# A change to a kernel

A Trainium2 kernel in Tile. Each change is traced through the code before it is run; then its result is given, and at the end why.

## The inputs

From the reference program:

~~~python
D_MODEL = 1024
BATCH = 1
SEQ = 256
DEPTH = 1
MOBA_HEADS = 8
MOBA_HEAD_DIM = 64
MOBA_WIDTH = MOBA_HEADS * MOBA_HEAD_DIM
MOBA_BLOCK = 256
MOBA_TOPK = 3
MOBA_Q_CHUNK = 16
ROPE_THETA = 10000.0
GLA_HEADS = 4
GLA_DK = D_MODEL // 4
GLA_DV = D_MODEL // 2
GLA_HEAD_K = GLA_DK // GLA_HEADS
GLA_HEAD_V = GLA_DV // GLA_HEADS
GLA_GATE_RANK = 16
GLA_GATE_NORM = 16.0
GLA_CHUNK = 64
N_BRANCH = 2
RMS_EPS = 1e-6
NEG_INF = -1e30
IN_SPLITS = (
    MOBA_WIDTH, MOBA_WIDTH, MOBA_WIDTH, MOBA_WIDTH,
    GLA_DK, GLA_DK, GLA_DV, GLA_DV,
    GLA_GATE_RANK,
    D_MODEL, D_MODEL,
)
N_IN = sum(IN_SPLITS)
kernel_name = "hybrid_moba_gla_gated_merge"
_drawn_inputs = setup_inputs
def setup_inputs(seed: int = 0) -> dict:
    key = jax.random.key(seed)
    ks = jax.random.split(key, 11)
    nrm = jax.random.normal
    return {
        "x": nrm(ks[0], (BATCH, SEQ, D_MODEL), jnp.float32),
        "norm_in_g": 1.0 + 0.01 * nrm(ks[1], (DEPTH, D_MODEL), jnp.float32),
        "w_in": nrm(ks[2], (DEPTH, D_MODEL, N_IN), jnp.float32) * D_MODEL ** -0.5,
        "b_merge": 0.01 * nrm(ks[3], (DEPTH, N_BRANCH, D_MODEL), jnp.float32),
        "w_gla_fg2": nrm(ks[4], (DEPTH, GLA_GATE_RANK, GLA_DK), jnp.float32) * GLA_GATE_RANK ** -0.5,
        "b_gla_fg": 0.1 * nrm(ks[5], (DEPTH, GLA_DK), jnp.float32),
        "gla_norm_g": 1.0 + 0.01 * nrm(ks[6], (DEPTH, GLA_HEAD_V), jnp.float32),
        "w_proj_a": nrm(ks[7], (DEPTH, MOBA_WIDTH, D_MODEL), jnp.float32) * MOBA_WIDTH ** -0.5,
        "w_proj_b": nrm(ks[8], (DEPTH, GLA_DV, D_MODEL), jnp.float32) * GLA_DV ** -0.5,
        "w_out": nrm(ks[9], (DEPTH, D_MODEL, D_MODEL), jnp.float32) * D_MODEL ** -0.5,
        "norm_f_g": 1.0 + 0.01 * nrm(ks[10], (D_MODEL,), jnp.float32),
    }
def setup_inputs(seed=0):
    import zlib
    import numpy as np
    out = dict(_drawn_inputs(seed))
    spreads = {}
    factors = {'norm_in_g': 8.0,
     'b_merge': 43.487,
     'b_gla_fg': 4.095,
     'gla_norm_g': 60.027,
     'norm_f_g': 34.052}
    for name, (base, spread) in spreads.items():
        noise = np.random.default_rng([zlib.crc32(name.encode()), seed]).standard_normal(out[name].shape)
        drawn = base * np.exp(spread * noise) if base else spread * noise
        out[name] = __import__('jax').numpy.asarray(drawn.astype(out[name].dtype))
    for name, factor in factors.items():
        out[name] = (out[name] * factor).astype(out[name].dtype)
    return out
~~~

## The kernel

This version passes the check below. Lines that stand in the diff are not repeated here, as marked.

~~~python
from contextlib import ExitStack
import numpy as np
import concourse.bass as bass
import concourse.tile as tile
from concourse import mybir
from concourse.masks import make_identity
# ... lines 7 to 12 stand in the diff
AX = mybir.AxisListType
PSUM = bass.MemoryType.PSUM
P = 128
S = 256
NT = S // P
D = 1024
KD = D // P
H = 8
DH = 64
HP = H // 2
GH = 4
GDV = 128
CH = 64
NC = S // CH
LEVELS = (32, 16, 8, 4, 2, 1)
NL = len(LEVELS)
EPS = 1e-6
NEG = -1e30
C_MQ, C_MK, C_MV, C_MG = 0, 512, 1024, 1536
C_GQ, C_GV, C_GG, C_FG, C_GA, C_GB = 2048, 2560, 3072, 3584, 3600, 4624
RANK = 16
def constants():
    half = DH // 2
    inv = (1.0 / (10000.0 ** (np.arange(half, dtype=np.float32) / np.float32(half)))).astype(np.float32)
    ang = np.arange(S, dtype=np.float32)[:, None] * inv[None, :]
    cos, sin = np.cos(ang).astype(np.float32), np.sin(ang).astype(np.float32)
    rope = np.concatenate([cos, cos, -sin, sin], axis=1)
    i = np.arange(P)
    causal = np.zeros((P, 2 * P), np.float32)
    causal[:, P:] = np.where(i[None, :] <= i[:, None], 0.0, NEG)
    t = np.arange(CH)
    w = np.zeros((CH, NL + 2, CH), np.float32)
    masks = np.zeros((CH, NL + 1, CH), np.int32)
    for n, step in enumerate(LEVELS):
        ref = (t // (2 * step)) * 2 * step + step - 1
        upper = t % (2 * step) >= step
        q = (t[:, None] > ref[None, :]) & (t[:, None] <= t[None, :])
        k = (t[:, None] > t[None, :]) & (t[:, None] <= ref[None, :])
        w[:, n] = np.where(upper[None, :], q, k)
        same = (t[:, None] // (2 * step)) == (t[None, :] // (2 * step))
        masks[:, n] = same & ~upper[:, None] & upper[None, :]
    w[:, NL] = t[:, None] <= t[None, :]
    w[:, NL + 1] = t[:, None] > t[None, :]
    masks[:, NL] = np.eye(CH)
    w = w.reshape(CH, -1)
    masks = masks.reshape(CH, -1)
    return {
        "rope": rope,
        "causal": causal,
        "sums": np.concatenate([w, w]),
        "masks": np.concatenate([masks, masks]),
    }
@with_exitstack
def layer(ctx, tc, x, norm_in_g, w_in, b_merge, w_fg2, b_fg, gla_g, w_pa, w_pb, w_out, norm_f_g,
# ... lines 67 to 212 stand in the diff
    KS = one.tile([P, 2, NC, CH], F32, name="KS")
    QP = one.tile([P, 2, NC, CH], F32, name="QP")
    K128 = one.tile([P, 2, P], F32, name="K128")
    Q128 = one.tile([P, 2, P], F32, name="Q128")
# ... lines 217 to 231 stand in the diff
        a = work.tile([P, NT, 256], F32, name="fa", tag="t512", bufs=4)
        g = work.tile([P, NT, 256], F32, name="fgg", tag="t512", bufs=4)
        nc.vector.tensor_scalar(g, fg, 0.0, None, op0=OP.min)
        nc.vector.scalar_tensor_tensor(a, g, 2.0, fg, op0=OP.mult, op1=OP.subtract)
        nc.scalar.activation(a, a, AF.Exp)
# ... lines 237 to 278 stand in the diff
            for l in ls:
                for g, (t, ct) in enumerate(order):
# ... lines 281 to 292 stand in the diff
                yield 1
        ready.add("levels")
# ... lines 295 to 316 stand in the diff
                    mm(oo, AT2[:, h % 2, h // 2, :], vals["GV"][:, 0, h * P:(h + 1) * P], start=True, stop=False)
                mm(oo, ATf[:, h % 2, t * 2 + h // 2, :], vals["GV"][:, t, h * P:(h + 1) * P], start=(t == 0), stop=True)
            sq = work.tile([P, 512], F32, name="sq", tag="t512", bufs=4)
            s4 = work.tile([P, 4], F32, name="s4")
            ob = work.tile([P, 512], F32, name="ob")
            nc.scalar.activation(sq, o, AF.Square)
            nc.vector.tensor_reduce(s4, sq.rearrange("p (h e) -> p h e", h=GH), axis=AX.X, op=OP.add)
            nc.vector.tensor_scalar(s4, s4, 1.0 / GDV, EPS, op0=OP.mult, op1=OP.add)
            nc.gpsimd.tensor_tensor(s4, s4, mhalf, op=OP.pow)
            for h in range(GH):
# ... lines 327 to 434 stand in the diff
            for t in range(NT):
                b = work.tile([P, 512], F32, name="rotb", tag="t512", bufs=4)
# ... lines 437 to 572 stand in the diff
            out_mm(t, n, 1)
            ns = slice(n * 512, (n + 1) * 512)
            nc.vector.tensor_add(y[:, t, ns], po[t, n], xt[:, t, ns])
            nc.scalar.activation(junk[:, ns], y[:, t, ns], AF.Square, accum_out=fss[:, t, n:n + 1])
        nc.vector.tensor_add(frs[:, t:t + 1], fss[:, t, 0:1], fss[:, t, 1:2])
        nc.vector.tensor_scalar(frs[:, t:t + 1], frs[:, t:t + 1], 1.0 / D, EPS, op0=OP.mult, op1=OP.add)
        nc.gpsimd.tensor_tensor(frs[:, t:t + 1], frs[:, t:t + 1], mhalf[:, :1], op=OP.pow)
        for n in range(2):
            ns = slice(n * 512, (n + 1) * 512)
            nc.vector.scalar_tensor_tensor(y[:, t, ns], y[:, t, ns], frs[:, t:t + 1], nfb[:, ns],
                                           op0=OP.mult, op1=OP.mult)
            nc.sync.dma_start(out[t * P:(t + 1) * P, ns], y[:, t, ns])
_INS = ["x", "norm_in_g", "w_in", "b_merge", "w_gla_fg2", "b_gla_fg", "gla_norm_g", "w_proj_a", "w_proj_b",
        "w_out", "norm_f_g"]
_ROWS = ("b_gla_fg", "gla_norm_g", "norm_f_g")
def kernel(**inputs):
    import concourse.bacc as _bacc
    from concourse.bass_utils import run_bass_kernel_spmd as _run
    nc = _bacc.Bacc("TRN2", target_bir_lowering=False, num_devices=1)
    arrays, args = {}, []
    def given(name, a):
        arrays[f"in_{name}_dram"] = a
        args.append(nc.dram_tensor(f"in_{name}_dram", a.shape, mybir.dt.from_np(a.dtype), kind="ExternalInput").ap())
    for name in _INS:
        a = np.ascontiguousarray(inputs[name])
        if name == "norm_f_g":
            a = a[None]
        elif name not in _ROWS:
            a = a[0]
        given(name, np.ascontiguousarray(a))
    for name, a in constants().items():
        given(name, np.ascontiguousarray(a))
    args.append(nc.dram_tensor("out_0_dram", (S, D), F32, kind="ExternalOutput").ap())
    with tile.TileContext(nc) as tc:
        layer(tc, *args)
    r = _run(nc, [arrays], core_ids=[0])
    return r.results[0]["out_0_dram"].reshape(1, S, D)
~~~

## The check

Each version is built for the chip and then run in the instruction-level simulator with its race detector on. The run must end, and the outputs must be finite and agree with the reference within bounds. A version can fail by a data race, a semaphore race, a deadlock, NaN or inf, wrong values, a read of memory that it has not written, or a refusal by the build. The simulator fills memory that was never written with NaN and refuses most reads of bytes that still belong to an earlier tile. Tile gives a tile its slot at its first write; tiles of one tag take their slots in the order in which the code first writes them, while other ready work may be reordered; a deadlock over slots is found when the kernel is built.

## Change 1, to the kernel above

~~~diff
--- before.py
+++ after.py
@@ -7,6 +7,7 @@
 from concourse._compat import with_exitstack
 F32 = mybir.dt.float32
 F32R = mybir.dt.float32r
+BF16 = mybir.dt.bfloat16
 I32 = mybir.dt.int32
 AF = mybir.ActivationFunctionType
 OP = mybir.AluOpType
@@ -67,146 +68,176 @@
           rope, causal, sums, masks, out):
     nc = tc.nc
     one = ctx.enter_context(tc.tile_pool(name="one", bufs=1))
-    ring = ctx.enter_context(tc.tile_pool(name="ring", bufs=3))
+    ring = ctx.enter_context(tc.tile_pool(name="ring", bufs=4))
     work = ctx.enter_context(tc.tile_pool(name="work", bufs=2))
     psum = ctx.enter_context(tc.tile_pool(name="psum", bufs=4, space=PSUM))
     ctx.enter_context(tc.manual_schedule())
-    mm = nc.tensor.matmul
+    clock = [0.0]
+    def mm(out, lhsT, rhs, start, stop):
+        nc.tensor.matmul(out, lhsT, rhs, start=start, stop=stop)
+        n = out.free_size() / 2400
+        clock[0] += n if rhs.dtype == F32R else 4 * n
+    def transpose(out, in_, identity):
+        nc.tensor.transpose(out, in_, identity)
+        clock[0] += 0.11
     def f32(ap):
         return ap.bitcast(F32)
-    def acc(name):
-        return psum.tile([P, 512], F32, name=name, tag="acc")
+    def flat(ap):
+        return ap.rearrange("p a b -> p (a b)")
+    def bank(name, tag="acc", bufs=4):
+        return psum.tile([P, 512], F32, name=name, tag=tag, bufs=bufs)
     def small(name):
-        return psum.tile([P, 512], F32, name=name, tag="small")
+        return bank(name, "small", 3)
+    chunks = []
+    groups = []
+    def group(kind, name, src, c0, n, nk, step=2):
+        ids = []
+        if kind == "F":
+            parts = [(c0 + p, 256, k0, 4) for p in range(0, n, 256) for k0 in range(0, nk, 4)]
+        else:
+            parts = [(c0, n, k0, step) for k0 in range(0, nk, step)]
+        for c, w, k0, k in parts:
+            ids.append(len(chunks))
+            chunks.append(dict(src=src, c0=c, n=w, k0=k0, nk=k))
+        groups.append(dict(kind=kind, name=name, ids=ids, nk=nk))
+    group("K", "mg", w_in, C_MG, 512, KD, 1)
+    group("G", "gg", w_in, C_GG, 528, KD)
+    group("F", "gqk", w_in, C_GQ, 512, KD)
+    group("T", "mq", w_in, C_MQ, 512, KD)
+    group("T", "mk", w_in, C_MK, 512, KD)
+    group("T", "mv", w_in, C_MV, 512, KD)
+    group("T", "gv", w_in, C_GV, 512, KD)
+    for n, c in (("ga", C_GA), ("gb", C_GB)):
+        for h in range(2):
+            group("F", f"{n}{h}", w_in, c + h * 512, 512, KD)
+    for h in range(2):
+        group("F", f"pa{h}", w_pa, h * 512, 512, 4)
+        group("F", f"pb{h}", w_pb, h * 512, 512, 4)
+    for h in range(2):
+        group("O", f"o{h}", w_out, h * 512, 512, KD)
+    WMAX = 1056
+    loaded = [0]
+    done = [0]
+    def load_to(n):
+        while loaded[0] < min(len(chunks), n):
+            c = chunks[loaded[0]]
+            size = c["nk"] * c["n"]
+            raw = ring.tile([P, WMAX], F32, name="raw", bufs=6)
+            c["raw"] = raw[:, :size]
+            nc.sync.dma_start(
+                c["raw"].rearrange("p (k n) -> p k n", n=c["n"]),
+                c["src"][c["k0"] * P:(c["k0"] + c["nk"]) * P, c["c0"]:c["c0"] + c["n"]].rearrange(
+                    "(k p) n -> p k n", p=P),
+            )
+            loaded[0] += 1
+    def split_to(n):
+        while done[0] < min(len(chunks), n):
+            c = chunks[done[0]]
+            size = c["nk"] * c["n"]
+            hi = ring.tile([P, WMAX], F32R, name="hi", bufs=4)
+            lo = ring.tile([P, WMAX], F32R, name="lo", bufs=4)
+            nc.scalar.copy(hi[:, :size], c["raw"])
+            nc.vector.tensor_sub(lo[:, :size], c["raw"], f32(hi[:, :size]))
+            c["hi"] = hi[:, :size].rearrange("p (k n) -> p k n", n=c["n"])
+            c["lo"] = lo[:, :size].rearrange("p (k n) -> p k n", n=c["n"])
+            done[0] += 1
+    def prefetch(i):
+        load_to(i + 5)
+        split_to(i + 3)
     xt = one.tile([P, NT, D], F32, name="xt")
-    for t in range(NT):
-        nc.sync.dma_start(xt[:, t, :], x[t * P:(t + 1) * P, :])
+    xr = x.rearrange("(t p) d -> p t d", p=P)
     vrow = one.tile([32, P], F32, name="vrow")
     nc.scalar.dma_start(vrow[0:8, :], norm_in_g.rearrange("(k p) -> k p", p=P))
+    nc.sync.dma_start(xt[:, :, :512], xr[:, :, :512])
     nc.scalar.dma_start(vrow[8:24, :], b_merge.rearrange("n (k p) -> (n k) p", p=P))
-    ident = one.tile([P, P], F32, name="ident")
-    make_identity(nc, ident)
-    mhalf = one.tile([P, 4], F32, name="mhalf")
-    nc.gpsimd.memset(mhalf, -0.5)
-    chunks = []
-    def chunk(src, c0, n, k0, nk, loads=None):
-        chunks.append(dict(src=src, c0=c0, n=n, k0=k0, nk=nk))
-        return len(chunks) - 1
-    groups = []
-    def group(kind, name, src, c0, n, nk, pieces, by="k"):
-        ids = []
-        if by == "k":
-            step = nk // pieces
-            for p in range(pieces):
-                ids.append(chunk(src, c0, n, p * step, step))
-        else:
-            for p in range(n // 256):
-                for k0 in range(0, nk, 4):
-                    ids.append(chunk(src, c0 + p * 256, 256, k0, 4))
-        groups.append(dict(kind=kind, name=name, ids=ids, nk=nk, n=n))
-    group("T", "gg", w_in, C_GG, 528, KD, 4)
-    group("F", "mg", w_in, C_MG, 512, KD, 4, "n")
-    group("T", "mq", w_in, C_MQ, 512, KD, 4)
-    group("T", "mk", w_in, C_MK, 512, KD, 4)
-    group("F", "gqk", w_in, C_GQ, 512, KD, 4, "n")
-    group("T", "mv", w_in, C_MV, 512, KD, 4)
-    group("T", "gv", w_in, C_GV, 512, KD, 4)
-    for n, c in (("ga", C_GA), ("gb", C_GB)):
-        for h in range(2):
-            group("F", f"{n}{h}", w_in, c + h * 512, 512, KD, 4, "n")
-    for h in range(2):
-        group("F", f"pa{h}", w_pa, h * 512, 512, 4, 2, "n")
-        group("F", f"pb{h}", w_pb, h * 512, 512, 4, 2, "n")
-    for h in range(2):
-        group("O", f"o{h}", w_out, h * 512, 512, KD, 4)
-    WMAX = 1056
-    def load(i):
-        c = chunks[i]
-        size = c["nk"] * c["n"]
-        raw = ring.tile([P, WMAX], F32, name="raw", bufs=6)
-        c["raw"] = raw[:, :size]
-        nc.sync.dma_start(
-            raw[:, :size].rearrange("p (k n) -> p k n", n=c["n"]),
-            c["src"][c["k0"] * P:(c["k0"] + c["nk"]) * P, c["c0"]:c["c0"] + c["n"]].rearrange(
-                "(k p) n -> p k n", p=P),
-        )
-    def split(i):
-        c = chunks[i]
-        size = c["nk"] * c["n"]
-        hi = ring.tile([P, WMAX], F32R, name="hi", bufs=4)
-        lo = ring.tile([P, WMAX], F32R, name="lo", bufs=4)
-        nc.scalar.copy(hi[:, :size], c["raw"])
-        nc.vector.tensor_sub(lo[:, :size], c["raw"], f32(hi[:, :size]))
-        c["hi"] = hi[:, :size].rearrange("p (k n) -> p k n", n=c["n"])
-        c["lo"] = lo[:, :size].rearrange("p (k n) -> p k n", n=c["n"])
-    loaded = [0]
-    done = [0]
-    def prefetch(i, ahead_load, ahead_split):
-        while loaded[0] < min(len(chunks), i + 1 + ahead_load):
-            load(loaded[0])
-            loaded[0] += 1
-        while done[0] < min(len(chunks), i + 1 + ahead_split):
-            split(done[0])
-            done[0] += 1
-    for i in range(4):
-        load(i)
-    loaded[0] = 4
+    load_to(2)
+    nc.sync.dma_start(xt[:, :, 512:], xr[:, :, 512:])
+    load_to(6)
     ropet = one.tile([P, NT, 4, 32], F32, name="ropet")
     causalt = one.tile([P, 2 * P], F32, name="causalt")
-    sumsf = one.tile([P, 512], F32, name="sumsf")
+    sumsf = work.tile([P, 512], F32, name="sumsf", tag="t512", bufs=4)
     masksb = one.tile([P, NL + 1, CH], I32, name="masksb")
     fgw = one.tile([32, 256], F32, name="fgw")
     ggb = one.tile([P, GDV], F32, name="ggb")
     nfb = one.tile([P, D], F32, name="nfb")
-    nc.scalar.dma_start(fgw[0:RANK, :], w_fg2)
-    nc.scalar.dma_start(fgw[RANK:RANK + 1, :], b_fg)
-    nc.scalar.dma_start(sumsf, sums)
-    nc.scalar.dma_start(ggb, gla_g.to_broadcast([P, GDV]))
-    nc.scalar.dma_start(ropet.rearrange("p t a b -> p t (a b)"), rope.rearrange("(t p) c -> p t c", p=P))
-    nc.scalar.dma_start(causalt, causal)
-    nc.scalar.dma_start(masksb.rearrange("p a b -> p (a b)"), masks)
-    nc.scalar.dma_start(nfb, norm_f_g.to_broadcast([P, D]))
-    ss = one.tile([P, NT], F32, name="ss")
-    rs = one.tile([P, NT], F32, name="rs")
-    xs = one.tile([P, NT, D], F32, name="xs", tag="m0")
+    small_loads = [
+        (ropet.rearrange("p t a b -> p t (a b)"), rope.rearrange("(t p) c -> p t c", p=P)),
+        (ggb, gla_g.to_broadcast([P, GDV])),
+        (fgw[0:RANK, :], w_fg2),
+        (fgw[RANK:RANK + 1, :], b_fg),
+        (sumsf, sums),
+        (flat(masksb), masks),
+        (causalt, causal),
+        (nfb, norm_f_g.to_broadcast([P, D])),
+    ]
+    zero = one.tile([P, 512], BF16, name="zero")
+    nc.vector.memset(zero, 0.0)
+    ones = one.tile([P, P], F32, name="ones")
+    nc.vector.memset(ones, 1.0)
+    mhalf = one.tile([P, 4], F32, name="mhalf")
+    nc.vector.memset(mhalf, -0.5)
+    start = one.tile([P, 1], F32, name="start")
+    nc.scalar.activation(start, mhalf[:, :1], AF.Sigmoid)
+    ident = one.tile([P, P], F32, name="ident")
+    make_identity(nc, ident)
+    idle = small("idle")
+    for _ in range(8):
+        nc.tensor.matmul(idle, zero[:, :P], zero, start=True, stop=True)
     xh = one.tile([P, KD, S], F32R, name="xh", tag="xh")
     xl = one.tile([P, KD, S], F32R, name="xl", tag="xl")
     vecs = one.tile([P, 24], F32, name="vecs")
-    vp = acc("vp")
-    nc.tensor.transpose(vp[:, :24], vrow[:24, :], ident[:24, :24])
+    vp = bank("vp")
+    transpose(vp[:, :24], vrow[:24, :], ident[:24, :24])
     nc.vector.tensor_copy(vecs, vp[:, :24])
-    xp = [small(f"xp{k}") for k in range(4)]
-    for t in range(NT):
-        nc.scalar.activation(xs[:, t, :], xt[:, t, :], AF.Square, accum_out=ss[:, t:t + 1])
-        nc.vector.tensor_scalar(rs[:, t:t + 1], ss[:, t:t + 1], 1.0 / D, EPS, op0=OP.mult, op1=OP.add)
-        nc.gpsimd.tensor_tensor(rs[:, t:t + 1], rs[:, t:t + 1], mhalf[:, :1], op=OP.pow)
-        nc.vector.tensor_scalar(xs[:, t, :], xt[:, t, :], rs[:, t:t + 1], None, op0=OP.mult)
-        for k in range(KD):
-            nc.tensor.transpose(xp[k // 2][:, (k % 2) * S + t * P:(k % 2) * S + t * P + P],
-                                xs[:, t, k * P:(k + 1) * P], ident)
-    for k in range(KD):
-        src = xp[k // 2][:, (k % 2) * S:(k % 2) * S + S]
-        nc.scalar.activation(xh[:, k, :], src, AF.Copy, scale=vecs[:, k:k + 1])
-        nc.vector.scalar_tensor_tensor(xl[:, k, :], src, vecs[:, k:k + 1], f32(xh[:, k, :]),
-                                       op0=OP.mult, op1=OP.subtract)
-        if k == 1:
-            prefetch(0, 3, 0)
-        if k == 3:
-            prefetch(1, 3, 0)
+    def x_part(half):
+        for q in range(2 * half, 2 * half + 2):
+            xp = bank(f"xp{q}").rearrange("p (k s) -> p k s", s=S)
+            for kk in range(2):
+                for t in range(NT):
+                    k = 2 * q + kk
+                    transpose(xp[:, kk, t * P:(t + 1) * P], xt[:, t, k * P:(k + 1) * P], ident)
+            for kk in range(2):
+                k = 2 * q + kk
+                nc.scalar.activation(xh[:, k, :], xp[:, kk, :], AF.Copy, scale=vecs[:, k:k + 1])
+                nc.vector.scalar_tensor_tensor(xl[:, k, :], xp[:, kk, :], vecs[:, k:k + 1], f32(xh[:, k, :]),
+                                               op0=OP.mult, op1=OP.subtract)
+            if half == 0:
+                split_to(q + 1)
+    ss = one.tile([P, NT, 2], F32, name="ss")
+    rs = one.tile([P, NT], F32, name="rs")
+    rB = one.tile([P, S], F32, name="rB")
+    junk = one.tile([P, D], F32, name="junk", tag="m0")
+    def squares(half):
+        cs = slice(half * 512, half * 512 + 512)
+        for t in range(NT):
+            nc.scalar.activation(junk[:, :512], xt[:, t, cs], AF.Square, accum_out=ss[:, t, half:half + 1])
+    def rms():
+        nc.vector.tensor_add(rs, ss[:, :, 0], ss[:, :, 1])
+        nc.vector.tensor_scalar(rs, rs, 1.0 / D, EPS, op0=OP.mult, op1=OP.add)
+        nc.gpsimd.tensor_tensor(rs, rs, mhalf[:, :NT], op=OP.pow)
+    def rms_rows():
+        r = bank("r")
+        for t in range(NT):
+            diag = work.tile([P, P], F32, name="diag")
+            nc.vector.tensor_scalar(diag, ident, rs[:, t:t + 1], None, op0=OP.mult)
+            mm(r[:, t * P:(t + 1) * P], ones, diag, start=True, stop=True)
+        nc.scalar.copy(rB, r[:, :S])
+    x_part(0)
     vals = {}
+    sg = {}
+    merged = []
     mgz = one.tile([P, HP, S], F32, name="mgz")
     ggz = one.tile([P, NT, 512], F32, name="ggz")
     gqT = one.tile([P, 2, S], F32, name="gqT")
     gkT = one.tile([P, 2, S], F32, name="gkT")
-    sg = {}
     oah = one.tile([P, HP, S], F32R, name="oah")
     oal = one.tile([P, HP, S], F32R, name="oal")
     obh = one.tile([P, GH, S], F32R, name="obh")
     obl = one.tile([P, GH, S], F32R, name="obl")
     qT = one.tile([P, HP, S], F32, name="qT")
     kT = one.tile([P, HP, S], F32, name="kT")
+    gfs = one.tile([P, NT, RANK], F32, name="gfs")
     gfT = one.tile([32, S], F32, name="gfT")
-    nc.gpsimd.memset(gfT, 1.0)
     sumsr = one.tile([P, 512], F32R, name="sumsr")
     gs = one.tile([P, 2, NT, 256], F32R, name="gs")
     EX = [one.tile([P, NC, 512], F32, name=f"EX{ct}", tag=f"EX{ct}") for ct in range(2)]
@@ -217,15 +248,23 @@
     AT = one.tile([P, 2, NT, 2, CH], F32, name="AT")
     ATf = one.tile([P, 2, NT * 2, P], F32, name="ATf")
     AT2 = one.tile([P, 2, 2, P], F32, name="AT2")
+    nc.gpsimd.memset(gfT, 1.0)
     nc.gpsimd.memset(AT, 0.0)
     nc.gpsimd.memset(ATf, 0.0)
     ready = set()
     def until(*names):
         while not all(n in ready for n in names):
-            yield 1
+            yield 0
+    halves64 = [slice(0, 64), slice(64, 128)]
     def gla():
         yield from until("gg")
+        yield 1.5
         nc.vector.tensor_copy(sumsr, sumsf)
+        tr = small("gft")
+        for t in range(NT):
+            transpose(tr[:RANK, t * P:(t + 1) * P], gfs[:, t, :], ident)
+        nc.scalar.copy(gfT[:RANK, :], tr[:RANK, :S])
+        yield 1.5
         fg = small("fg").rearrange("p (t c) -> p t c", t=NT)
         for t in range(NT):
             mm(fg[:, t, :], gfT[:RANK + 1, t * P:(t + 1) * P], fgw[:RANK + 1, :], start=True, stop=True)
@@ -237,42 +276,43 @@
         nc.scalar.activation(a, a, AF.Ln, bias=1.0)
         nc.vector.tensor_sub(g, g, a)
         for r in range(2):
-            o = 1 - r
-            rr, oo = slice(r * 64, r * 64 + 64), slice(o * 64, o * 64 + 64)
+            rr, oo = halves64[r], halves64[1 - r]
             nc.vector.tensor_copy(gs[rr, r], g[rr])
             nc.vector.tensor_sub(gs[oo, r], g[rr], f32(gs[rr, r]))
-        yield 4
+        yield 11
         for ct in range(2):
             for c in range(NC):
                 e = small("e")
                 mm(e, gs[:, c % 2, c // 2, ct * P:(ct + 1) * P], sumsr, start=True, stop=True)
                 nc.scalar.activation(EX[ct][:, c, :], e, AF.Exp, scale=1.0 / 16)
-                yield 1
+                yield 0.9
         yield from until("gqk")
+        yield 2
         ex = [e.rearrange("p c (l t) -> p c l t", l=NL + 2) for e in EX]
         q4 = gqT.rearrange("p a (c t) -> p a c t", t=CH)
         k4 = gkT.rearrange("p a (c t) -> p a c t", t=CH)
         def halves(ap, n, which):
             return ap.rearrange("p g (b h j) -> p g b h j", h=2, j=n)[:, :, :, which, :]
-        for l, n in enumerate(LEVELS):
+        def factors(l):
+            n = LEVELS[l]
             for ct in range(2):
                 for which, src in ((0, k4), (1, q4)):
                     e = halves(ex[ct][:, :, l, :], n, which)
                     nc.vector.tensor_mul(e, e, halves(src[:, ct], n, which))
+        order = [(t, ct) for t in range(NT) for ct in range(2)]
+        ATr = AT.rearrange("p r t a s -> p r (t a) s")
+        for l in range(NL):
+            factors(l)
             yield 1
+        last = NL * CH + CH - 1
         for ct in range(2):
             nc.vector.tensor_mul(KS[:, ct], ex[ct][:, :, NL + 1, :], k4[:, ct])
             nc.vector.tensor_mul(QP[:, ct], ex[ct][:, :, NL, :], q4[:, ct])
-        yield 1
-        for ct in range(2):
-            last = NL * CH + CH - 1
             nc.vector.tensor_scalar(K128[:, ct, :CH], KS[:, ct, 0, :], EX[ct][:, 1, last:last + 1], None, op0=OP.mult)
             nc.vector.tensor_scalar(Q128[:, ct, CH:], QP[:, ct, 3, :], EX[ct][:, 2, last:last + 1], None, op0=OP.mult)
         nc.gpsimd.tensor_copy(K128[:, :, CH:], KS[:, :, 1, :])
         nc.gpsimd.tensor_copy(Q128[:, :, :CH], QP[:, :, 2, :])
-        order = [(t, ct) for t in range(NT) for ct in range(2)]
-        half = [slice(0, 64), slice(64, 128)]
-        ATr = AT.rearrange("p r t a s -> p r (t a) s")
+        yield 1
         for l0 in range(0, NL + 1, 2):
             ls = range(l0, min(l0 + 2, NL + 1))
             a = [small(f"a{r}").rearrange("p (l g t) -> p l g t", l=2, t=CH) for r in range(2)]
@@ -281,12 +321,12 @@
                     for par in range(2):
                         c = 2 * t + par
                         for r in range(2):
-                            rows = half[r]
+                            rows = halves64[r]
                             if l < NL:
                                 lhs = rhs = ex[ct][rows, c, l, :]
                             else:
                                 lhs, rhs = gkT[rows, ct, c * CH:(c + 1) * CH], gqT[rows, ct, c * CH:(c + 1) * CH]
-                            mm(a[r][half[par], l - l0, g, :], lhs, rhs, start=True, stop=True)
+                            mm(a[r][halves64[par], l - l0, g, :], lhs, rhs, start=True, stop=True)
                 for r in range(2):
                     nc.vector.copy_predicated(ATr[:, r], masksb[:, l:l + 1, :].to_broadcast([P, 4, CH]),
                                               a[r][:, l - l0])
@@ -295,22 +335,23 @@
         a = [small(f"b{r}")[:64, :256].rearrange("p (g t) -> p g t", t=CH) for r in range(2)]
         for g, (t, ct) in enumerate(order):
             for r in range(2):
-                mm(a[r][:, g, :], KS[half[r], ct, 2 * t, :], QP[half[r], ct, 2 * t + 1, :], start=True, stop=True)
+                mm(a[r][:, g, :], KS[halves64[r], ct, 2 * t, :], QP[halves64[r], ct, 2 * t + 1, :],
+                   start=True, stop=True)
         for r in range(2):
             nc.scalar.copy(ATf[:64, r, :, CH:], a[r])
             nc.scalar.copy(ATf[:64, r, :, :CH], ATr[:64, r])
             nc.scalar.copy(ATf[64:, r, :, CH:], ATr[64:, r])
-        yield 1
+        yield 2
         a = [small(f"c{r}")[:, :256].rearrange("p (g t) -> p g t", t=P) for r in range(2)]
         for ct in range(2):
             for r in range(2):
-                mm(a[r][:, ct, :], K128[half[r], ct, :], Q128[half[r], ct, :], start=True, stop=True)
+                mm(a[r][:, ct, :], K128[halves64[r], ct, :], Q128[halves64[r], ct, :], start=True, stop=True)
         for r in range(2):
             nc.scalar.copy(AT2[:, r], a[r])
         yield from until("gv")
-        yield 2
+        yield 3
         for t in range(NT):
-            o = small("o")
+            o = bank("o", "side", 1)
             for h in range(GH):
                 oo = o[:, h * P:(h + 1) * P]
                 if t:
@@ -327,108 +368,107 @@
                 hs = slice(h * P, (h + 1) * P)
                 nc.vector.scalar_tensor_tensor(ob[:, hs], o[:, hs], s4[:, h:h + 1], ggz[:, t, hs],
                                                op0=OP.mult, op1=OP.mult)
-            yield 3
+            yield 7
             tr = small("tr")
             for h in range(GH):
-                nc.tensor.transpose(tr[:, h * P:(h + 1) * P], ob[:, h * P:(h + 1) * P], ident)
+                transpose(tr[:, h * P:(h + 1) * P], ob[:, h * P:(h + 1) * P], ident)
             tr = tr.rearrange("p (h t) -> p h t", t=P)
             nc.scalar.copy(obh[:, :, t * P:(t + 1) * P], tr)
             nc.vector.tensor_sub(obl[:, :, t * P:(t + 1) * P], tr, f32(obh[:, :, t * P:(t + 1) * P]))
             yield 1
         ready.add("ob")
+    rotated = {}
+    pvs = {}
+    def rotary(name, dst):
+        yield from until(name)
+        yield 6
+        for pair in range(2):
+            tr = small("qk")
+            for i in range(2):
+                hp = 2 * pair + i
+                for t in range(NT):
+                    transpose(tr[:, i * S + t * P:i * S + (t + 1) * P], rotated[name][:, t, hp * P:(hp + 1) * P], ident)
+            nc.scalar.copy(flat(dst[:, 2 * pair:2 * pair + 2, :]), tr)
+            yield 1
+        ready.add(name + "T")
+    def head(h):
+        rows, hp = halves64[h % 2], h // 2
+        sc = small("sc")
+        mm(sc[:, :P], qT[rows, hp, :P], kT[rows, hp, :P], start=True, stop=True)
+        mm(sc[:, P:P + S], qT[rows, hp, P:], kT[rows, hp, :], start=True, stop=True)
+        sm = work.tile([P, 384], F32, name="sm", bufs=4)
+        mx = work.tile([P, 2], F32, name="mx", bufs=4)
+        den = work.tile([P, 2], F32, name="den", bufs=4)
+        parts = ((slice(0, P), causalt[:, P:]), (slice(P, 3 * P), causalt))
+        for t, (cs, mask) in enumerate(parts):
+            nc.vector.tensor_tensor_reduce(sm[:, cs], sc[:, cs], mask, 1.0, -3e38, op0=OP.add,
+                                           op1=OP.max, accum_out=mx[:, t:t + 1])
+        nc.vector.tensor_scalar(mx, mx, -0.125, None, op0=OP.mult)
+        for t, (cs, mask) in enumerate(parts):
+            nc.scalar.activation(sm[:, cs], sm[:, cs], AF.Exp, bias=mx[:, t:t + 1], scale=0.125,
+                                 accum_out=den[:, t:t + 1])
+        nc.vector.reciprocal(den, den)
+        for t, (cs, mask) in enumerate(parts):
+            nc.vector.tensor_scalar(sm[:, cs], sm[:, cs], den[:, t:t + 1], None, op0=OP.mult)
+        yield 6
+        pt = small("pt")
+        for j in range(3):
+            transpose(pt[:, j * P:(j + 1) * P], sm[:, j * P:(j + 1) * P], ident)
+        pts = work.tile([P, 384], F32, name="pts", bufs=3)
+        nc.scalar.copy(pts, pt[:, :384])
+        yield 2.5
+        pair = h // 4
+        if h % 4 == 0:
+            pvs[pair] = bank("pv", "side", 1)
+        pv = pvs[pair][rows, (h % 4 // 2) * S:(h % 4 // 2) * S + S]
+        vs = slice(h * DH, (h + 1) * DH)
+        mm(pv, vals["V"][:, 0, vs], pts[:, :S], start=True, stop=False)
+        mm(pv[:, P:], vals["V"][:, 1, vs], pts[:, S:], start=False, stop=True)
+        if h % 4 == 3:
+            hs = slice(2 * pair, 2 * pair + 2)
+            oa = work.tile([P, 512], F32, name="oa", tag="t512", bufs=4)
+            nc.vector.tensor_mul(oa, pvs[pair], flat(mgz[:, hs, :]))
+            nc.scalar.copy(flat(oah[:, hs, :]), oa)
+            nc.vector.tensor_sub(flat(oal[:, hs, :]), oa, f32(flat(oah[:, hs, :])))
+            ready.add(f"oa{pair}")
     def attention():
-        rot = {}
-        for name, dst in (("mq", qT), ("mk", kT)):
-            yield from until(name)
-            for pair in range(2):
-                tr = small("qk")
-                for i in range(2):
-                    hp = 2 * pair + i
-                    for t in range(NT):
-                        nc.tensor.transpose(tr[:, i * S + t * P:i * S + (t + 1) * P],
-                                            rotated[name][:, t, hp * P:(hp + 1) * P], ident)
-                nc.scalar.copy(dst[:, 2 * pair:2 * pair + 2, :].rearrange("p a b -> p (a b)"), tr)
-                yield 1
-            ready.add("qT" if name == "mq" else "kT")
-        yield from until("mv")
-        for pair in range(2):
-            pv = None
-            probs = {}
-            for stage in range(6):
-                if stage < 4:
-                    h = 4 * pair + stage
-                    rows, hp = slice((h % 2) * 64, (h % 2) * 64 + 64), h // 2
-                    sc = small("sc")
-                    mm(sc[:, :P], qT[rows, hp, :P], kT[rows, hp, :P], start=True, stop=True)
-                    mm(sc[:, P:P + S], qT[rows, hp, P:], kT[rows, hp, :], start=True, stop=True)
-                    sm = work.tile([P, 384], F32, name="sm", bufs=3)
-                    mx = work.tile([P, 2], F32, name="mx", bufs=3)
-                    den = work.tile([P, 2], F32, name="den", bufs=3)
-                    parts = ((slice(0, P), causalt[:, P:]), (slice(P, 3 * P), causalt))
-                    for t, (cs, mask) in enumerate(parts):
-                        nc.vector.tensor_tensor_reduce(sm[:, cs], sc[:, cs], mask, 1.0, -3e38, op0=OP.add,
-                                                       op1=OP.max, accum_out=mx[:, t:t + 1])
-                    nc.vector.tensor_scalar(mx, mx, -0.125, None, op0=OP.mult)
-                    for t, (cs, mask) in enumerate(parts):
-                        nc.scalar.activation(sm[:, cs], sm[:, cs], AF.Exp, bias=mx[:, t:t + 1], scale=0.125,
-                                             accum_out=den[:, t:t + 1])
-                    nc.vector.reciprocal(den, den)
-                    for t, (cs, mask) in enumerate(parts):
-                        nc.vector.tensor_scalar(sm[:, cs], sm[:, cs], den[:, t:t + 1], None, op0=OP.mult)
-                    probs[stage] = sm
-                    yield 1
-                if stage >= 2:
-                    s = stage - 2
-                    h = 4 * pair + s
-                    pt = small("pt")
-                    for j in range(3):
-                        nc.tensor.transpose(pt[:, j * P:(j + 1) * P], probs[s][:, j * P:(j + 1) * P], ident)
-                    pts = work.tile([P, 384], F32, name="pts", bufs=3)
-                    nc.scalar.copy(pts, pt[:, :384])
-                    yield 1
-                    if s == 0:
-                        pv = small("pv")
-                    pvs = pv[(h % 2) * 64:(h % 2) * 64 + 64, (s // 2) * S:(s // 2) * S + S]
-                    vs = slice(h * DH, (h + 1) * DH)
-                    mm(pvs, vals["V"][:, 0, vs], pts[:, :S], start=True, stop=False)
-                    mm(pvs[:, P:], vals["V"][:, 1, vs], pts[:, S:], start=False, stop=True)
-            oa = work.tile([P, 512], F32, name="oa", tag="t512", bufs=4)
-            hs = slice(2 * pair, 2 * pair + 2)
-            nc.vector.tensor_mul(oa, pv, mgz[:, hs, :].rearrange("p a b -> p (a b)"))
-            nc.scalar.copy(oah[:, hs, :].rearrange("p a b -> p (a b)"), oa)
-            nc.vector.tensor_sub(oal[:, hs, :].rearrange("p a b -> p (a b)"), oa,
-                                 f32(oah[:, hs, :].rearrange("p a b -> p (a b)")))
-            yield 1
+        yield from until("mqT", "mkT", "mv")
+        yield 1
+        for h in range(H):
+            start_side(head(h))
+            yield 2.6
+        yield from until("oa0", "oa1")
         ready.add("oa")
-    rotated = {}
-    class Side:
-        def __init__(self, gen):
-            self.gen, self.wait, self.over = gen, 0, False
-        def tick(self):
-            if self.over:
-                return
-            if self.wait > 1:
-                self.wait -= 1
-                return
-            try:
-                self.wait = next(self.gen)
-            except StopIteration:
-                self.over = True
-    sides = [Side(gla()), Side(attention())]
+    sides = []
+    def start_side(gen):
+        sides.append([gen, 0.0])
     def tick():
-        for s in sides:
-            s.tick()
-    def after(g, ps):
-        name = g["name"]
+        for s in list(sides):
+            if s[1] <= clock[0]:
+                try:
+                    s[1] = next(s[0]) + clock[0]
+                except StopIteration:
+                    sides.remove(s)
+    def wait_for(*names):
+        while not all(n in ready for n in names):
+            clock[0] += 0.5
+            tick()
+    start_side(gla())
+    start_side(rotary("mq", qT))
+    start_side(rotary("mk", kT))
+    start_side(attention())
+    def after_rows(name, ps):
         if name == "gg":
-            nc.scalar.copy(gfT[:RANK, :], ps[2][:RANK, :S])
             for t in range(NT):
-                sgm = work.tile([P, 512], F32, name="sgm", tag="t512", bufs=4)
-                nc.scalar.activation(sgm, ps[t], AF.Sigmoid)
-                nc.vector.tensor_mul(ggz[:, t, :], ps[t], sgm)
-                nc.gpsimd.tensor_mul(ggz[:, t, :].rearrange("p (h e) -> p h e", h=GH),
-                                     ggz[:, t, :].rearrange("p (h e) -> p h e", h=GH),
-                                     ggb[:, None, :].to_broadcast([P, GH, GDV]))
+                nc.vector.tensor_scalar(gfs[:, t, :], ps[t, 1][:, 248:264], rs[:, t:t + 1], None, op0=OP.mult)
+            for t in range(NT):
+                for b, n in ((0, 264), (1, 248)):
+                    sgm = work.tile([P, 512], F32, name="sgm", tag="t512", bufs=4)
+                    nc.scalar.activation(sgm[:, :n], ps[t, b][:, :n], AF.Sigmoid, scale=rs[:, t:t + 1])
+                    nc.vector.scalar_tensor_tensor(ggz[:, t, b * 264:b * 264 + n], ps[t, b][:, :n], rs[:, t:t + 1],
+                                                   sgm[:, :n], op0=OP.mult, op1=OP.mult)
+                z = ggz[:, t, :].rearrange("p (h e) -> p h e", h=GH)
+                nc.gpsimd.tensor_mul(z, z, ggb[:, None, :].to_broadcast([P, GH, GDV]))
         elif name in ("mq", "mk"):
             r = one.tile([P, NT, 512], F32, name="rot" + name, tag="V" if name == "mq" else "GV")
             rotated[name] = r
@@ -437,136 +477,154 @@
                 p4 = ps[t].rearrange("p (h a d) -> p h a d", a=2, d=32)
                 b4 = b.rearrange("p (h a d) -> p h a d", a=2, d=32)
                 r3 = r[:, t, :].rearrange("p (h d) -> p h d", d=64)
-                cos = ropet[:, t, 0:2, :].rearrange("p a d -> p (a d)")
+                cos = flat(ropet[:, t, 0:2, :])
                 nc.vector.tensor_mul(r3, ps[t].rearrange("p (h d) -> p h d", d=64),
                                      cos[:, None, :].to_broadcast([P, H, 64]))
                 for a in range(2):
                     nc.vector.tensor_mul(b4[:, :, a, :], p4[:, :, 1 - a, :],
                                          ropet[:, t, 2 + a:3 + a, :].to_broadcast([P, H, 32]))
                 nc.gpsimd.tensor_add(r[:, t, :], r[:, t, :], b)
-        elif name == "mv":
-            while not {"qT", "kT"} <= ready:
-                tick()
-            vals["V"] = one.tile([P, NT, 512], F32, name="V", tag="V")
+        elif name in ("mv", "gv"):
+            if name == "mv":
+                wait_for("mqT", "mkT")
+            v = one.tile([P, NT, 512], F32, name=name, tag="V" if name == "mv" else "GV")
+            vals["V" if name == "mv" else "GV"] = v
             for t in range(NT):
-                nc.scalar.copy(vals["V"][:, t, :], ps[t])
-        elif name == "gv":
-            vals["GV"] = one.tile([P, NT, 512], F32, name="GV", tag="GV")
-            for t in range(NT):
-                nc.scalar.copy(vals["GV"][:, t, :], ps[t])
+                nc.scalar.activation(v[:, t, :], ps[t], AF.Copy, scale=rs[:, t:t + 1])
         ready.add(name)
-    def after_bank(g, b, ps):
-        name = g["name"]
-        if name == "mg":
-            sgm = work.tile([P, 512], F32, name="sgm", tag="t512", bufs=4)
-            nc.scalar.activation(sgm, ps, AF.Sigmoid)
-            nc.vector.tensor_mul(mgz[:, 2 * b:2 * b + 2, :].rearrange("p a b -> p (a b)"), ps, sgm)
-        elif name == "gqk":
-            if b == 0:
-                nc.scalar.activation(gqT.rearrange("p a b -> p (a b)"), ps, AF.Copy, scale=0.125)
-            else:
-                nc.vector.tensor_copy(gkT.rearrange("p a b -> p (a b)"), ps)
+    rB2 = rB[:, None, :].to_broadcast([P, 2, S])
+    def after_bank(name, b, ps):
+        p2 = ps.rearrange("p (a s) -> p a s", s=S)
+        if name == "gqk":
+            nc.vector.scalar_tensor_tensor((gqT, gkT)[b], p2, (0.125, 1.0)[b], rB2, op0=OP.mult, op1=OP.mult)
         elif name[:2] in ("ga", "gb"):
             br = name[:2] == "gb"
+            d = int(name[2]) * 4 + b * 2
+            s = sg[name[:2]]
+            nc.vector.tensor_mul(s[:, d:d + 2, :], p2, rB2)
             for i in range(2):
-                d = int(name[2]) * 4 + b * 2 + i
-                nc.scalar.activation(sg[name[:2]][:, d, :], ps[:, i * S:(i + 1) * S], AF.Sigmoid,
-                                     bias=vecs[:, 8 + 8 * br + d:9 + 8 * br + d])
+                v = 8 + 8 * br + d + i
+                nc.scalar.activation(s[:, d + i, :], s[:, d + i, :], AF.Sigmoid, bias=vecs[:, v:v + 1])
         elif name[:2] == "pa":
             d = int(name[2]) * 4 + b * 2
-            s = sg["ga"][:, d:d + 2, :].rearrange("p a b -> p (a b)")
+            s = flat(sg["ga"][:, d:d + 2, :])
             nc.vector.tensor_mul(s, ps, s)
         elif name[:2] == "pb":
             d = int(name[2]) * 4 + b * 2
-            sl = slice(d, d + 2)
-            fl = lambda ap: ap[:, sl, :].rearrange("p a b -> p (a b)")
+            def cut(ap):
+                return flat(ap[:, d:d + 2, :])
             m = work.tile([P, 512], F32, name="m", tag="t512", bufs=4)
-            nc.vector.tensor_mul(m, ps, fl(sg["gb"]))
-            nc.vector.tensor_add(m, m, fl(sg["ga"]))
-            nc.scalar.copy(fl(merged[0]), m)
-            nc.vector.tensor_sub(fl(merged[1]), m, f32(fl(merged[0])))
-    merged = []
+            nc.vector.tensor_mul(m, ps, cut(sg["gb"]))
+            nc.vector.tensor_add(m, m, cut(sg["ga"]))
+            nc.scalar.copy(cut(merged[0]), m)
+            nc.vector.tensor_sub(cut(merged[1]), m, f32(cut(merged[0])))
+    def three(o, ah, al, bh, bl, first, last):
+        mm(o, ah, bh, start=first, stop=False)
+        mm(o, ah, bl, start=False, stop=False)
+        mm(o, al, bh, start=False, stop=last)
     for g in groups:
-        ids = g["ids"]
-        name = g["name"]
-        if g["kind"] == "T":
-            ps = [acc(f"{name}{t}") for t in range(NT)]
-            if name == "gg":
-                ps.append(acc("fgp"))
+        ids, name = g["ids"], g["name"]
+        if g["kind"] == "K":
+            ps = [small(f"{name}{f}") for f in range(3)] + [bank(f"{name}3", "side", 1)]
             for i in ids:
-                prefetch(i, 4, 2)
+                c = chunks[i]
+                k = c["k0"]
+                if k == 2:
+                    x_part(1)
+                    squares(0)
+                load_to(i + 5)
+                split_to(i + 3)
+                nc.sync.dma_start(*small_loads[k])
+                if k == 4:
+                    squares(1)
+                    rms()
+                    rms_rows()
+                for f in range(4):
+                    fs = slice(f * P, (f + 1) * P)
+                    three(ps[f][:, :S], c["hi"][:, 0, fs], c["lo"][:, 0, fs], xh[:, k, :], xl[:, k, :],
+                          k == 0, k == KD - 1)
+            for f in range(4):
+                nc.vector.tensor_mul(mgz[:, f, :], ps[f][:, :S], rB)
+            sgm = one.tile([P, HP, S], F32, name="mgs", tag="m0")
+            nc.scalar.activation(sgm, mgz, AF.Sigmoid)
+            nc.gpsimd.tensor_mul(mgz, mgz, sgm)
+            for t in range(NT):
+                r = flat(ropet[:, t])
+                nc.vector.tensor_scalar(r, r, rs[:, t:t + 1], None, op0=OP.mult)
+        elif g["kind"] == "G":
+            ps = {(t, b): bank(f"{name}{t}{b}") for t in range(NT) for b in range(2)}
+            for i in ids:
+                prefetch(i)
                 c = chunks[i]
                 for kk in range(c["nk"]):
                     k = c["k0"] + kk
-                    first, last = k == 0, k == KD - 1
                     for t in range(NT):
                         ts = slice(t * P, (t + 1) * P)
-                        mm(ps[t], xh[:, k, ts], c["hi"][:, kk, :512], start=first, stop=False)
-                        mm(ps[t], xh[:, k, ts], c["lo"][:, kk, :512], start=False, stop=False)
-                        mm(ps[t], xl[:, k, ts], c["hi"][:, kk, :512], start=False, stop=last)
-                    if name == "gg":
-                        o = ps[2][:RANK, :S]
-                        mm(o, c["hi"][:, kk, 512:528], xh[:, k, :], start=first, stop=False)
-                        mm(o, c["hi"][:, kk, 512:528], xl[:, k, :], start=False, stop=False)
-                        mm(o, c["lo"][:, kk, 512:528], xh[:, k, :], start=False, stop=last)
+                        for b in range(2):
+                            bs = slice(b * 264, (b + 1) * 264)
+                            three(ps[t, b][:, :264], xh[:, k, ts], xl[:, k, ts], c["hi"][:, kk, bs],
+                                  c["lo"][:, kk, bs], k == 0, k == KD - 1)
                     tick()
-            after(g, ps)
+            after_rows(name, ps)
+        elif g["kind"] == "T":
+            ps = [bank(f"{name}{t}") for t in range(NT)]
+            for i in ids:
+                prefetch(i)
+                c = chunks[i]
+                for kk in range(c["nk"]):
+                    k = c["k0"] + kk
+                    for t in range(NT):
+                        ts = slice(t * P, (t + 1) * P)
+                        three(ps[t], xh[:, k, ts], xl[:, k, ts], c["hi"][:, kk, :], c["lo"][:, kk, :],
+                              k == 0, k == KD - 1)
+                        tick()
+            after_rows(name, ps)
         elif g["kind"] == "F":
             src = {"pa": (oah, oal), "pb": (obh, obl)}.get(name[:2], (xh, xl))
-            if name[:2] == "pa":
-                while "oa" not in ready:
-                    tick()
-            if name[:2] == "pb":
-                while "ob" not in ready:
-                    tick()
             if name == "ga0":
                 sg["ga"] = one.tile([P, KD, S], F32, name="sa", tag="m0")
             if name == "gb0":
-                while "levels" not in ready:
-                    tick()
+                wait_for("levels")
                 sg["gb"] = one.tile([P, KD, S], F32, name="sb", tag="EX0")
+            if name == "pa0":
+                wait_for("oa")
             if name == "pb0":
-                mh = one.tile([P, KD, S], F32R, name="mh", tag="xh")
-                ml = one.tile([P, KD, S], F32R, name="ml", tag="xl")
-                merged.extend([mh, ml])
+                wait_for("ob")
+                merged.extend(one.tile([P, KD, S], F32R, name=n, tag=t) for n, t in (("mh", "xh"), ("ml", "xl")))
             nk = g["nk"]
             per = nk // 4
             for b in range(len(ids) // per):
                 i = ids[b * per]
-                prefetch(i + per - 1, 4, 2)
-                ps = acc(name)
+                prefetch(i + per - 1)
+                ps = bank(name)
                 for j in range(2):
                     o = ps[:, j * S:(j + 1) * S]
                     fs = slice(j * P, (j + 1) * P)
                     for k in range(nk):
                         c = chunks[i + k // 4]
-                        mm(o, c["hi"][:, k % 4, fs], src[0][:, k, :], start=(k == 0), stop=False)
-                        mm(o, c["hi"][:, k % 4, fs], src[1][:, k, :], start=False, stop=False)
-                        mm(o, c["lo"][:, k % 4, fs], src[0][:, k, :], start=False, stop=(k == nk - 1))
-                        if k % 4 == 3:
+                        three(o, c["hi"][:, k % 4, fs], c["lo"][:, k % 4, fs], src[0][:, k, :], src[1][:, k, :],
+                              k == 0, k == nk - 1)
+                        if k % 2 == 1:
                             tick()
-                after_bank(g, b, ps)
+                after_bank(name, b, ps)
             ready.add(name)
-        else:
-            pass
     oids = [i for g in groups if g["kind"] == "O" for i in g["ids"]]
     po = {}
     y = one.tile([P, NT, D], F32, name="y", tag="m0")
-    junk = one.tile([P, D], F32, name="junk", tag="EX1")
+    junk = one.tile([P, D], F32, name="junk2", tag="EX1")
     fss = one.tile([P, NT, 2], F32, name="fss")
     frs = one.tile([P, NT], F32, name="frs")
     def out_mm(t, n, half):
         for k in range(4 * half, 4 * half + 4):
             c = chunks[oids[4 * n + k // 2]]
-            kk = k % 2
             ts = slice(t * P, (t + 1) * P)
-            mm(po[t, n], merged[0][:, k, ts], c["hi"][:, kk, :], start=(k == 0), stop=False)
-            mm(po[t, n], merged[0][:, k, ts], c["lo"][:, kk, :], start=False, stop=False)
-            mm(po[t, n], merged[1][:, k, ts], c["hi"][:, kk, :], start=False, stop=(k == KD - 1))
-    prefetch(oids[-1], 0, 0)
+            three(po[t, n], merged[0][:, k, ts], merged[1][:, k, ts], c["hi"][:, k % 2, :], c["lo"][:, k % 2, :],
+                  k == 0, k == KD - 1)
+    load_to(len(chunks))
+    split_to(len(chunks))
     for n in range(2):
         for t in range(NT):
-            po[t, n] = small(f"po{t}{n}")
+            po[t, n] = bank(f"po{t}{n}")
             out_mm(t, n, 0)
     for t in range(NT):
         for n in range(2):
~~~

### Trace

1. The diff, hunk by hunk:
   - Header: adds `BF16`.
   - Setup: `mm` and `transpose` now advance `clock[0]`. PSUM tags become `acc` 4, `small` 3 and `side` 1. Groups are reordered with `mg` first as kind K. x is loaded by column halves, `xh`/`xl` no longer carry the rms factor, and `rB` is new.
   - gla: fine gate via `gfs`, yields in clock units, and `o` moves to `side`.
   - Attention: one generator per head, with `pv` in `side`.
   - Groups: K, G, T and F loops, with the rms factor applied at evacuation. The tail takes `po` from `acc`.

2. PSUM space is 4 + 3 + 1 = 8 banks of 2 KiB, all that the Trainium skill gives a partition. `idle` takes a `small` slot, has no reader, and is free after eight matmuls. K holds three `small` and one `side`; `x_part` and `rms_rows` take `acc` singly. G takes four `acc` after those are evacuated. These close.

3. Is the deferred rms right? The scale `vecs` acts per feature and `rs` per token, so they commute through the matmul. `mgz` is multiplied by `rB`. gqk gets `rB2` with 0.125 or 1.0, and ga/gb get `rB2` before the sigmoid. mq and mk go through `ropet` scaled by `rs`; mv and gv take `scale=rs`. In gg, b=1 starts at column 264, so `[:, 248:264]` is columns 512 to 527, the fine gate. `rB[i, s]` is the column sum of a diagonal, which is `rs[s]`. This closes.

4. Who writes before the first read? `small_loads[k]` has eight entries for eight K chunks, so `ropet` is loaded at k=0 and `nfb` at k=7. `ss` half 0 is written at k=2 and half 1 at k=4, before `rms()`. `gfT` row 16 keeps its memset 1.0. `sumsf` shares `t512` (4 slots) with four `sgm` tiles before its read; three slots rotate. `sa` takes `m0` after `mgs` has been read. These close.

5. Does the weight ring hold? At chunk i, `load_to(i + 5)` reaches raw i+4 and `split_to(i + 3)` reaches hi i+2, whose slot was freed by i-2. For F with two chunks, hi i+3 takes the slot of i-1. In the tail, hi 4 and 5 take the slots of 0 and 1, and 6 and 7 those of 4 and 5, before the second halves. This closes.

6. Can `small` with 3 slots lock? Level tiles `a[0], a[1]` are held over one yield. Each of `qk`, `sc`, `pt` is written and evacuated within a single generator step, so the third slot serves them. This closes.

7. `side` has one slot, and `pv` spans four heads: `if h % 4 == 0: pvs[pair] = bank("pv", "side", 1)`. It is last read at `h % 4 == 3`. `o = bank("o", "side", 1)` is written by gla. Question: can `o` be emitted between head 0 and head 3? The clock decides, taken as 0 at the start of G.
   - G adds 8 × 1.32 = 10.56. gqk ends near 21.9 (with 0.22 and 0.85 of side work).
   - mq ends near 32.9 and mk near 44.9.
   - mv ends near 64.6, since five levels at 1.71 and four rotary steps fall inside it.
   - In gv, attention passes its `until` at 66.9 and creates head 0 near 69.9. Scores follow at 70.5, `pt` at 78.0, and `pv` at 80.9.

8. Continuing: heads 1, 2 and 3 are created near 72.7, 76.1 and 79.0. Their score steps run at 73.3, 76.7 and 79.6, and each yields 6. Head 1 writes `pv` at 84.4, the last gv tick; gv ends near 85.4. At 86.0 gla passes `until("gv")` and yields 3, so it wakes at 89.0. Head 3 does `pt` at 86.7 and wakes at 89.5; head 2 writes `pv` at 88.3. The next tick is at 89.6, and gla stands first in `sides`. So the four `o` matmuls are emitted before head 3's `pv` matmuls.

9. A second crossing, less sensitive to a tick: after the first `o`, gla yields 7, transposes, yields 1, and emits the second `o` near 99. `pvs[1]` opens with head 4 near 94 and closes with head 7 near 105. The second `o` also falls inside an open `pv`, and no `until` or `wait_for` ties `o` to `oa0` or `oa1`.

10. What follows for the slot? The first write of `o` needs `pv` released. That release needs `tensor_mul(oa, pvs[pair], ...)`, which needs head 3's matmuls, emitted on the tensor queue after `o`. If the emitted order holds on that queue, as `tc.manual_schedule()` suggests by name, `o` waits for work behind itself and slot assignment finds a cycle. If the scheduler may lift head 3's ready matmuls past the blocked `o`, the tensor queue alone does not close the cycle, since head 3's `pt` was emitted earlier. The printed lines do not settle what `manual_schedule` permits. The Trainium skill says of the tensor engine that only weight loads are pulled ahead and matmuls stay in program order, so the chip itself gives no escape.

11. Weighing: arithmetic, space, ring and first reads close. The open place is the single `side` slot shared by a long-lived `pv` and an `o` interleaved by the clock, crossed twice by the hand count. The forecast is a slot deadlock at build, with the remaining doubt on how far ready matmuls may be reordered.

Verdict before the run: it deadlocks (chance of passing: 42 in 100).

### Result

The version deadlocked.

~~~text
DeadlockException: Deadlock detected!
Tile o_1372 (needed by I-1373, InstMatmult from kernel.py::77) is waiting for a slot of tag 'side' of pool 'psum' (bufs=1); all of that tag's slots are held by pv_1269.
Tile raw_1648 (needed by I-1649, InstDMACopy from kernel.py::127) is waiting for a slot of tag 'raw' (without tag= or offset=, a tile's tag is its name) of pool 'ring' (bufs=6); all of that tag's slots are held by raw_1313, raw_1315, raw_1464, raw_1466, raw_1577, raw_1579.
If the tiles on a line above must be live at the same time, raise bufs= for their tag or give some of them another tag.
  line 664, in kernel: with tile.TileContext(nc) as tc:
~~~

## Trying a fix

Steps 7 to 10 hold: `o_1372`, first written by matmul I-1373, waits for `side` (bufs=1), held by `pv_1269`, whose last readers stand behind it. `raw_1648` backs up likewise. `o` lives within one generator step, so it must leave `side`; a `small` slot serves it.

~~~diff
--- before.py
+++ after.py
@@ -352,5 +352,5 @@
         yield 3
         for t in range(NT):
-            o = bank("o", "side", 1)
+            o = small("o")
             for h in range(GH):
                 oo = o[:, h * P:(h + 1) * P]
~~~

Both `o` tiles are written and read before `yield 7`, and the held level pair `a` is finished by then, so three `small` slots suffice. In `side` only `pv` remains after `mg3`; heads keep their list order, so head 3 releases it before head 4 writes. PSUM stays at 8 banks and SBUF is unchanged, though by hand count nearly full. The remaining risk is a fault hidden behind this one, such as values or SBUF space. Chance of passing: 88 in 100.

The patched version passed the check.

The pass confirms that with `o` in `small` no slot wait closes a cycle; the patched version was not run on a chip. For the check the patch cures the fault and adds no wait on `oa0` or `oa1`. It gives up the separate bank for `o`, which again competes with `sc`, `qk` and `pt` for `small`. A wait on `oa0` and `oa1` before `o` is another place to mend; no run tested it.

## Why change 1 failed

The deciding rule is stated in the check: tiles of one tag get their slots at their first writes, in written order, and a deadlock over slots is found at build. A cycle arises when a tile's first write waits for a slot and, for every tile that holds one of its tag's slots, the last use, or work which that use needs, can only be ordered after the waiting write. Being written later in the code is not enough by itself: in the tail `split_to(len(chunks))` writes the later `hi` tiles before the matmuls that use the earlier ones, and the patched version passes. Here head 3's matmuls, which the last read of `pv` needs, go to the same engine as the waiting matmul of `o`. Before the change `o` and `pv` both came from `small`, whose pool gives four slots, so one open `pv` left others free.

On a chip. The build stops while the instructions are being ordered, so no program exists and nothing reaches a chip.

The trace in hindsight. The forecast was right. Step 7 found the shared single slot, step 8 an order that crosses it, and step 10 the cycle.

The words "Steps 7 to 10 hold" in the try need one exception. In step 7 only two of the "four rotary steps", the two that transpose for mk, add to the clock inside mv, 0.44 each, and 64.6 is the sum with just those two.

The recount agrees on 10.56 for G and 1.71 per level. The finer times of steps 8 and 9 remain hand estimates: the first crossing hung on one tick. Step 10 left open whether ready matmuls could pass the blocked `o`; the result settles that nothing opened the cycle. Step 10's reading of `tc.manual_schedule()` by its name was a guess. The patched version passed with only the tag of `o` changed, so the arithmetic and the other tags hold under the check.

To carry over. When a change makes interleaved generators share a tag, count the tiles that can be open at once against its slots. If they can exceed the slots, check whether the last use of a tile that holds one, or work which that use needs, can be ordered only after the first write that waits.
